# A change to a kernel

A Trainium2 kernel in raw Bass. Each change is traced through the code before it is run; then its result is given, and at the end why.

## The inputs

From the reference program:

~~~python
D_MODEL = 2048
BATCH = 1
SEQ = 256
DEPTH = 2
CHUNK = 64
N_MIXERS = 2
N_GDN_LAYERS = (DEPTH + 1) // 2
N_S5_LAYERS = DEPTH // 2
GDN_K_HEADS = 16
GDN_V_HEADS = 32
GDN_HEAD_K = 128
GDN_HEAD_V = 128
GDN_CONV = 4
GDN_KEY_DIM = GDN_K_HEADS * GDN_HEAD_K
GDN_VAL_DIM = GDN_V_HEADS * GDN_HEAD_V
GDN_CONV_DIM = 2 * GDN_KEY_DIM + GDN_VAL_DIM
GDN_PROJ_DIM = GDN_CONV_DIM + GDN_VAL_DIM + 2 * GDN_V_HEADS
S5_GROUP_CH = 16
S5_GROUPS = D_MODEL // S5_GROUP_CH
S5_STATE = 64
FF_DIM = 4 * D_MODEL
PLE_DIM = 256
NORM_EPS = 1e-6
L2_EPS = 1e-6
kernel_name = 'hybrid_gdn_s5_stream_encoder'
~~~

The reference program's inputs, by name, type and shape:

~~~text
x: float32 [1, 256, 2048]
p: float32 [2, 1, 256, 256]
norm_mix: float32 [2, 2048]
norm_mlp: float32 [2, 2048]
norm_ple: float32 [2, 2048]
norm_final: float32 [2048]
gdn_w_in: float32 [1, 2048, 12352]
gdn_conv_w: float32 [1, 4, 8192]
gdn_a_log: float32 [1, 32]
gdn_dt_bias: float32 [1, 32]
gdn_o_norm: float32 [1, 128]
gdn_w_out: float32 [1, 4096, 2048]
s5_w_in: float32 [1, 2048, 2048]
s5_lam_re: float32 [1, 128, 64]
s5_lam_im: float32 [1, 128, 64]
s5_log_step: float32 [1, 128]
s5_b_re: float32 [1, 128, 64, 16]
s5_b_im: float32 [1, 128, 64, 16]
s5_c_re: float32 [1, 128, 16, 64]
s5_c_im: float32 [1, 128, 16, 64]
s5_d: float32 [1, 2048]
s5_w_out: float32 [1, 2048, 4096]
mlp_w_up: float32 [2, 2048, 8192]
mlp_w_down: float32 [2, 8192, 2048]
ple_w_proj: float32 [2, 256, 2048]
ple_w_gate: float32 [2, 2048, 2048]
~~~

## The kernel

This version passes the check below. Parts that the changes do not touch are left out, as marked.

~~~python
import math
from contextlib import ExitStack
import concourse.bass as bass
from concourse import mybir
ALU = mybir.AluOpType
ACT = mybir.ActivationFunctionType
F32 = mybir.dt.float32
F32R = mybir.dt.float32r
def span(x, n):
    return slice(x, x + n) if isinstance(x, int) else bass.ds(x, n)
P = 128
NT = 256
# ... lines 13 to 15 left out
KH = 16
# ... lines 17 to 22 left out
V_MIX, V_MLP, V_PLE, V_FIN, V_D = 0, 32, 64, 96, 112
H_BETA, H_NGC, H_BHALF, H_BEXP, H_KD, H_COLS = 0, 4, 8, 12, 14, 16
# ... lines 25 to 39 left out
def trunk(nc, t, out):
    with ExitStack() as ctx:
        S = Sems(nc, ctx)
        def sb(name, shape, dt=F32, scope=ctx):
            return scope.enter_context(nc.sbuf_tensor(name, shape, dt))
        bank = [ctx.enter_context(nc.psum_tensor(f"bank{i}", [P, 512], F32)) for i in range(8)]
        acc = bank[0:2]
        A, B, C, Dk, E, F = bank[2:8]
# ... lines 48 to 67 left out
        ga = sb("ga", [P, 12, 64], F32, g4)
# ... lines 69 to 84 left out
        ident, ones = consts[:, 0:128], consts[:, 128:256]
# ... lines 86 to 89 left out
        def gs(name, shape, dt=F32):
            return sb(name, shape, dt, g1)
        masks = gs("masks", [P, 5, P])
        U, SAME, M16N, ML1, ML2 = (masks[:, i, :] for i in range(5))
        conv_w = gs("conv_w", [P, 4, 64])
        gt = gs("gt", [P, KH, H_COLS])
# ... lines 96 to 101 left out
        g0.close()
        pre = gs("pre", [P, 4, NT + 4])
        y = gs("y", [P, 4, NT])
        z = gs("z", [P, 2, NT])
# ... lines 106 to 118 stand in the diff
            return sb(name, shape, dt, g2)
        raw.append(ls("raw3", [P, KT * P]))
        h = ls("h", [P, KT, NT])
        sqb = ls("sqb", [P, 2, NT])
# ... lines 123 to 208 left out
        def split_lo(eng, n, q, slot, par):
            eng.wait_ge(S("hi_ready"), 4 * n + q + 1)
            c = slice(q * QK * P, (q + 1) * QK * P)
            eng.tensor_tensor(w_lo[par][:, c], raw[slot][:, c], w_hi[par][:, c].bitcast(F32),
                              ALU.subtract).then_inc(S("lo_ready"), 1)
# ... lines 214 to 225 left out
        def half_copy(eng, n_end, tau, par, first=False, later=0):
            eng.wait_ge(S("weights_used"), 4 * n_end + later)
            if not first:
                eng.wait_ge(S("acc_freed"), tau - 1)
            eng.activation(half[:, par, :], acc[par][:, NT:2 * NT], ACT.Copy).then_inc(S("half_copied"), 1)
        def sum_halves(eng, tau, par, dst):
            eng.wait_ge(S("half_copied"), tau + 1)
            eng.tensor_tensor(dst, acc[par][:, 0:NT], half[:, par, :], ALU.add).then_inc(S("acc_freed"), 1)
# ... lines 234 to 240 left out
        def norm_hi(eng, tile, gain):
            eng.activation(act[:, span(tile, 1), 0:NT], h[:, span(tile, 1), :], ACT.Copy,
                           scale=vec[:, span(tile + gain, 1)]).then_inc(S("norm_hi"), 1)
        def norm_lo(eng, k, tile, gain):
            eng.wait_ge(S("norm_hi"), tile + (KT * k + 1))
            eng.scalar_tensor_tensor(act[:, span(tile, 1), NT:2 * NT], h[:, span(tile, 1), :], vec[:, span(tile + gain, 1)],
                                     act[:, span(tile, 1), 0:NT].bitcast(F32), ALU.mult, ALU.subtract).then_inc(S("act_ready"), 1)
# ... lines 248 to 253 left out
        def norm_sum(eng, k):
            eng.wait_ge(S("sq_summed"), KT * (k + 1) + 1)
            eng.matmul(F[:, 0:NT], ones, sqb[:, 0, :], start=True, stop=True).then_inc(S("sq_summed"), 1)
        def norm_root(eng, k):
            eng.wait_ge(S("sq_summed"), 2 + KT * (k + 1))
            eng.activation(rms[:, :], F[:, 0:NT], ACT.Sqrt, scale=1.0 / D, bias=eps[:, 0:1]).then_inc(S("rms_root"), 1)
# ... lines 260 to 306 left out
        def _(sp):
# ... lines 308 to 326 left out
            for c in range(2):
                n = GDN_CHUNKS - 2 + c
                col = 8192 + 256 * (KH - 1) + P * c
# ... lines 330 to 365 left out
            def sub_loads(name, i, j):
                n0 = plan[name][0]
                col = lambda step, off: span(i * step + off, P) if not isinstance(i, int) else slice(i * step + off, i * step + off + P)
# ... lines 369 to 382 left out
                if name[:3] == "ple":
                    if l or not isinstance(i, int) or j >= 2:
                        sp.wait_ge(S("projected"), i * 4 + (16 * l + j - 1))
                    sp.dma_start(wp[:, j % 2, :, :], w_pp_d[l][:, :, col(512, j * P)]).then_inc(S(f"wp_in{j % 2}"), 16)
# ... lines 387 to 425 left out
        def _(pe):
# ... lines 427 to 441 left out
            pe.transpose(F[:, P:P + 64], rows[0:64, 4, :], ident[0:64, 0:64]).then_inc(S("vectors_turned"), 1)
            pe.wait_ge(S("params_in"), 16 * N_PARAMS)
            pe.transpose(A[:, 0:P], rows[:, 0, :], ident).then_inc(S("vectors_turned"), 1)
# ... lines 445 to 464 left out
            def squared_lengths(r):
                pe.wait_ge(S("sq_ready"), r + 1)
                pe.matmul(Dk[:, :], ones, sq[:, :, :].rearrange("p m q -> p (m q)"), start=True, stop=True).then_inc(S("ssum"), 1)
            def key_products(r):
                pe.wait_ge(S("qkn_ready"), r + 1)
                for b in range(2):
                    mm = pe.matmul(F[:, b * P:(b + 1) * P], kq[:, 1, b, :], kq[:, 1, b, :], start=True, stop=True)
                mm.then_inc(S("kk_done"), 1)
            kq = qkn[:, :, :].rearrange("p (a b) q -> p a b q", a=2)
            for n in range(4):
                for q in range(QUARTERS):
# ... lines 476 to 478 left out
                    if n == 2 and q == 1:
                        pe.wait_ge(S("setup_vectors"), 8)
                        pe.transpose(F[0:64, 0:P], ga[:, 0, :], ident).then_inc(S("gc_turned"), 1)
                if n == 1:
# ... lines 483 to 485 left out
                    g_all = ga[:, 8, :]
# ... lines 487 to 493 left out
            def four(bk, lhs, rhs, name, turn_=False):
                for m in range(4):
                    if turn_:
                        mm = pe.transpose(bk[:, m * P:(m + 1) * P], lhs[:, m, :], ident)
# ... lines 498 to 522 stand in the diff
                    four(C, P4T, P4, "power_done")
                    w("o_normed")
# ... lines 525 to 562 stand in the diff
                    for b in range(2):
# ... lines 564 to 601 stand in the diff
                    for hd in range(2):
                        dst = B[:, hd * NT + P:hd * NT + 2 * P]
                        pe.matmul(dst, state[:, hd, :], qeT[:, hd, :], start=True, stop=False)
                        if hd == 0:
                            w("VN_ready", 2, 2)
                        mm = pe.matmul(dst, VN[:, 2 + hd, :], qkT[:, 2 + hd, :], start=False, stop=True)
                    mm.then_inc(S("chunk_done"), 1)
                elif s == 16:
                    w("osq_ready")
                    pe.matmul(E[:, :], ones, osq[:, :, :].rearrange("p m q -> p (m q)"), start=True, stop=True).then_inc(S("osum_done"), 1)
            def head(r, last):
                for s in range(24):
                    if s < 8 or not last:
# ... lines 615 to 617 left out
                    if s == 16 and not last:
                        squared_lengths(r + 1)
                    core(r, s)
                    if s == 21 and not last:
# ... lines 622 to 625 left out
            def turn_p(l):
                pe.wait_ge(S("p_in"), 16 * (l + 1))
                for e in range(2):
                    for b in range(2):
                        mm = pe.transpose(E[:, e * NT + b * P:e * NT + (b + 1) * P], pn[:, b, e * P:(e + 1) * P], ident)
# ... lines 631 to 665 left out
            def outputs(ct, i, j):
# ... lines 667 to 670 left out
                for a in range(4):
                    dst = (C, Dk)[j % 2][:, a * 64:(a + 1) * 64]
# ... lines 673 to 705 left out
            for name, (n0, t0, rounds, chunks, tiles) in plan.items():
# ... lines 707 to 726 left out
                def product_round(i):
                    for j in range(2 if name == "s5out" and isinstance(i, int) else 0, 4):
# ... lines 729 to 732 left out
                        for q in range(QUARTERS):
                            if name in norm_of and j == 0 and isinstance(i, int):
                                pe.wait_ge(S("act_ready"), 1 + KT * norm_of[name] + QK * (q + 1))
                            if name == "gout" and j == 0 and q == 0:
                                pe.wait_ge(S("mid_lo"), 1 + KH)
# ... lines 738 to 777 left out
        def _(se):
# ... lines 779 to 786 left out
            def A_(dst, src, f=ACT.Copy, **kw):
                return se.activation(dst, src, f, **kw)
# ... lines 789 to 797 left out
            for dst, src, name in params:
                se.dma_start(dst, src, allow_slow_non_contiguous=dst.shape[-1] == 1).then_inc(S(name), 16)
            se.wait_ge(S("vectors_turned"), 1)
            link(A_(cf[:, 0:2, :].rearrange("p a b -> p (a b)"), F[:, 0:P]))
            A_(cf[:, 2, :], F[:, P:P + 64], ACT.Exp).then_inc(S("vectors_ready"), 1)
# ... lines 803 to 809 left out
            A_(stat[:, 2:4], stat[:, 0:2], ACT.Sqrt, scale=1.0 / D, bias=eps[:, 0:1]).then_inc(S("x_squared"), 1)
            se.wait_ge(S("vectors_turned"), 2)
            A_(vec[:, :], A[:, 0:P]).then_inc(S("vectors_ready"), 1)
# ... lines 813 to 815 left out
            for kt in range(KT):
                se.wait_ge(S("x_turned"), kt // 2 + 1)
                A_(act[:, kt, 0:NT], (C, Dk, E, F)[kt // 2 % 4][:, (kt % 2) * NT:(kt % 2 + 1) * NT],
                   scale=vec[:, V_MIX + kt:V_MIX + kt + 1]).then_inc(S("x_hi"), 1)
# ... lines 820 to 824 left out
            A_(conv_w[:, :, :].rearrange("p a b -> p (a b)"), A[:, P:3 * P]).then_inc(S("vectors_ready"), 1)
            se.wait_ge(S("ba_done"), 1)
            A_(ba_out[:, :], A[:, :]).then_inc(S("ba_out"), 1)
# ... lines 828 to 833 left out
            A_(gv(0), v[:, :, 0, :], ACT.Exp, scale=-1.0).then_inc(S("setup_functions"), 1)
            se.wait_ge(S("setup_vectors"), 4)
            A_(ga[:, 5, :], ga[:, 4, :], ACT.Exp, scale=-1.0).then_inc(S("setup_functions"), 1)
            se.wait_ge(S("setup_vectors"), 5)
            A_(ga[:, 6, :], ga[:, 5, :], ACT.Ln).then_inc(S("setup_functions"), 1)
# ... lines 839 to 842 left out
            A_(cf[:, 12, :], cf[:, 10, :], ACT.Sin, scale=0.5).then_inc(S("setup_functions"), 1)
            A_(cf[:, 13, :], cf[:, 13, :], ACT.Sin).then_inc(S("setup_functions"), 1)
            for g in range(8):
                se.wait_ge(S("x_turned"), 8 + g + 1)
                se.wait_ge(S("x_squared"), 2)
                A_(h0[:, 2 * g:2 * g + 2, :].rearrange("p k n -> p (k n)"), (C, Dk, E, F)[g % 4][:, :]).then_inc(S("h0_ready"), 1)
            se.wait_ge(S("gc_done"), 1)
            A_(ga[:, 9, :], B[:, 0:64], ACT.Exp).then_inc(S("setup_functions"), 1)
            se.wait_ge(S("setup_vectors"), 8)
            A_(ga[:, 11, :], ga[:, 11, :], ACT.Exp).then_inc(S("setup_functions"), 1)
            def gate_tanh(n, par, src, ready, v_ready, first=False):
# ... lines 854 to 856 left out
                A_(tanh[:, par, :], src, ACT.Tanh, scale=0.5).then_inc(S("tanh_ready"), 1)
            fl = lambda a: a[:, :, :].rearrange("p m q -> p (m q)")
            def squares(r, gated):
                se.wait_ge(S("gated"), gated)
                A_(fl(sq), y[:, 0:2, :].rearrange("p a n -> p (a n)"), ACT.Square).then_inc(S("sq_ready"), 1)
            def inverse_lengths(r, o_too):
                se.wait_ge(S("ssum"), r + 1)
                A_(fl(rn), Dk[:, :], ACT.Ln, scale=0.25, bias=eps[:, 0:1]).then_inc(S("lengths_read"), 1)
# ... lines 865 to 867 left out
                A_(fl(rn), fl(rn), ACT.Exp, scale=-0.5).then_inc(S("qk_inverse"), 1)
                if o_too:
                    o_inverse(r - 1)
            def o_lengths(r):
                se.wait_ge(S("osum_done"), r + 1)
                A_(fl(orn), E[:, :], ACT.Ln, scale=1.0 / (128 * 128), bias=eps[:, 0:1]).then_inc(S("o_log"), 1)
            def o_inverse(r):
                se.wait_ge(S("o_log"), r + 2)
                A_(fl(orn), fl(orn), ACT.Exp, scale=-0.5).then_inc(S("o_inverse"), 1)
            def decays(r):
                if isinstance(r, int) and r == 0:
                    se.wait_ge(S("gc_saved"), 32)
                else:
                    se.wait_ge(S("gcr_in"), 16 * r)
                se.wait_ge(S("hs_ready"), r + 1)
                if not isinstance(r, int) or r:
                    se.wait_ge(S("qkT_ready"), r)
                    se.wait_ge(S("qeT_ready"), r)
                for m in range(4):
                    mm = A_(dec[:, m, :], gcr[:, m, :], ACT.Abs, bias=hs[:, H_NGC + m:H_NGC + m + 1])
                mm.then_inc(S("gc_distance"), 1)
                A_(fl(erow), gcr[:, 2:4, :].rearrange("p m q -> p (m q)"), ACT.Exp).then_inc(S("erow_ready"), 1)
                se.wait_ge(S("gc_distance"), r + 1)
                A_(fl(dec), fl(dec), ACT.Exp, scale=-1.0).then_inc(S("dec_ready"), 1)
            for n in range(3):
                half_copy(se, n + 1, n, n % 2, first=n < 2)
                if n == 0:
                    se.wait_ge(S("gc_turned"), 1)
                    A_(gcT[0:64, :], F[0:64, 0:P]).then_inc(S("gc_turned_out"), 1)
# ... lines 897 to 902 left out
                if n == 2:
                    inverse_lengths(0, False)
                    decays(0)
            se.wait_ge(S("h_saved"), 16)
# ... lines 907 to 962 stand in the diff
                    A_(fl(osq), B[:, :], ACT.Square).then_inc(S("osq_ready"), 1)
                elif s == 21:
                    w("oy_ready")
                    A_(mid[:, span(2 * r, 2), 0:NT] if not isinstance(r, int) else mid[:, 2 * r:2 * r + 2, 0:NT],
                       oy[:, :, :].rearrange("p (a m) q -> p a (m q)", a=2)).then_inc(S("mid_hi"), 1)
            def around(r, s, last):
                n = 6 * r
                if s == 0:
                    half_copy(se, n + 4, n + 3, 1)
                elif s == 1:
                    gate_tanh(n + 2, 0, y[:, 2, :], "conv_done", 4 * r + 3)
                elif s == 4:
                    half_copy(se, n + 5, n + 4, 0)
# ... lines 976 to 983 stand in the diff
                    return
                if s == 10:
                    gate_tanh(n + 5, 1, y[:, 0, :], "conv_done", 4 * r + 5)
# ... lines 987 to 995 stand in the diff
                elif s == 17:
                    gate_tanh(n + 7, 1, z[:, 1, :], "acc_freed", n + 8)
                elif s == 20:
                    half_copy(se, n + 9, n + 8, 0)
            def head(r, last):
                for s in range(24):
                    ahead = {17: (17, 18, 19), 18: (), 19: ()}
                    for s_ in ahead.get(s, (s,)):
                        if s_ >= 8 and last:
                            continue
                        c, q = s_ // 4, s_ % 4
                        m = 5 + c
                        if last and c == 1:
# ... lines 1009 to 1020 stand in the diff
                            o_inverse(r)
                        else:
                            inverse_lengths(r + 1, True)
# ... lines 1024 to 1036 left out
            def tile_post(name, i, j, tj):
                n0, t0, rounds, chunks, tiles = plan[name]
                tau = i * tiles + (t0 + tj)
                half_copy(se, i * 4 + (n0 + j + 1), tau, tj % 2, later=3 if name == "s5out" and isinstance(i, int) and j == 0 else 0)
# ... lines 1041 to 1044 left out
                elif name[:3] == "ple":
                    se.wait_ge(S("scaled"), i * 4 + (scaled_before[name] + j + 1))
                    A_(tanh[:, j % 2, :], summed[:, j % 2, :], ACT.Tanh, scale=0.5).then_inc(S("gate_tanh"), 1)
                elif name == "s5out" and j % 2:
                    se.wait_ge(S("acc_freed"), tau + 1)
                    A_(tanh[:, 1, :], summed[:, 1, :], ACT.Tanh, scale=0.5).then_inc(S("glu_tanh"), 1)
# ... lines 1051 to 1054 left out
            def unit_out(v):
# ... lines 1056 to 1058 left out
                A_(b_out[:, :], C[:, :]).then_inc(S("b_copied"), 1)
# ... lines 1060 to 1099 left out
            def gelu(step, ct, j):
                if step == 0:
# ... lines 1102 to 1104 left out
                    A_(gl[:, 0, :], (C, Dk)[j % 2][:, 0:NT], ACT.Square, scale=math.sqrt(0.044715)).then_inc(S("gelu_sq"), 1)
                elif step == 1:
                    se.wait_ge(S("gelu_arg"), ct + 1)
                    A_(gl[:, 0, :], gl[:, 1, :], ACT.Tanh, scale=math.sqrt(2 / math.pi)).then_inc(S("gelu_tanh"), 1)
            def s5_hi(ct, i, j):
                se.wait_ge(S("z_turned"), ct + 1)
                A_(mid[:, idx(ct), 0:NT].rearrange("p o (c t) -> p (o c) t", t=4), (E, F)[j % 2][:, 0:NT].rearrange("p (t c) -> p c t", t=4),
                   scale=0.5).then_inc(S("s5_hi"), 1)
# ... lines 1113 to 1130 left out
            for name, (n0, t0, rounds, chunks, tiles) in plan.items():
                last_phase = name == list(plan)[-1]
                if name[:3] == "ple":
                    l = int(name[3])
                    if l:
                        se.wait_ge(S("p_turned"), 2)
                        A_(pT[:, :, :].rearrange("p e n -> p (e n)"), E[:, :]).then_inc(S("pT_ready"), 1)
# ... lines 1138 to 1155 left out
                def product_round(i):
                    for j in range(4):
# ... lines 1158 to 1160 left out
                        if name == "ple0" and j == 0 and isinstance(i, int):
                            se.wait_ge(S("p_turned"), 1)
                            A_(pT[:, :, :].rearrange("p e n -> p (e n)"), E[:, :]).then_inc(S("pT_ready"), 1)
# ... lines 1164 to 1375 left out
        def _(ve):
# ... lines 1377 to 1383 left out
            TT, TS, STT = ve.tensor_tensor, ve.tensor_scalar, ve.scalar_tensor_tensor
            ve.wait_ge(S("lam_in"), 16 * LAM_PARAMS)
            ve.tensor_copy(rows[0:64, 4, :].rearrange("p (g q) -> p g q", g=2),
                           ls2[0:64, 0:2].unsqueeze(2).to_broadcast([64, 2, 64])).then_inc(S("steps_ready"), 1)
# ... lines 1388 to 1415 left out
            for kt in range(KT):
                ve.wait_ge(S("x_hi"), 2 * (kt // 2) + 2)
                STT(act[:, kt, NT:2 * NT], (C, Dk, E, F)[kt // 2 % 4][:, (kt % 2) * NT:(kt % 2 + 1) * NT],
                    vec[:, V_MIX + kt:V_MIX + kt + 1], act[:, kt, 0:NT].bitcast(F32), ALU.mult,
                    ALU.subtract).then_inc(S("act_ready0"), 1)
            ve.wait_ge(S("ba_out"), 1)
            TT(ba_hl[:, :, 1, :], ba_w.rearrange("p (k n) -> p k n", k=KT), ba_hl[:, :, 0, :].bitcast(F32),
               ALU.subtract).then_inc(S("ba_lo"), 1)
# ... lines 1424 to 1435 left out
            STT(ga[:, 4, :], ga[:, 3, :], -1.0, ga[:, 3, :], ALU.mult, ALU.max).then_inc(S("setup_vectors"), 1)
# ... lines 1437 to 1444 left out
            TS(ga[:, 5, :], ga[:, 5, :], 1.0, None, ALU.add).then_inc(S("setup_vectors"), 1)
# ... lines 1446 to 1449 left out
            link(STT(c_(8), c_(4), -1.0, c_(4), ALU.mult, ALU.max))
            link(TS(c_(8), c_(8), 1.0, None, ALU.is_lt))
            link(TT(c_(7), c_(7), c_(5), ALU.subtract))
# ... lines 1453 to 1456 left out
            link(STT(ga[:, 7, :], ga[:, 3, :], 0.0, ga[:, 6, :], ALU.max, ALU.add))
            STT(gv(8), gv(7), -1.0, abias[:, 2, :].unsqueeze(1).to_broadcast([P, 2, 32]), ALU.mult,
                ALU.mult).then_inc(S("setup_vectors"), 1)
            for q in range(QUARTERS):
                split_lo(ve, 2, q, 2, 0)
# ... lines 1462 to 1464 left out
            link(STT(c_(12), c_(12), -2.0, c_(13), ALU.mult, ALU.add))
# ... lines 1466 to 1477 left out
            link(TT(c_(8), c_(12), c_(1), ALU.mult))
            link(TT(c_(6), c_(6), c_(8), ALU.subtract))
            TT(s_(4), c_(6), c_(5), ALU.mult).then_inc(S("setup_vectors"), 1)
            ve.wait_ge(S("setup_functions"), 8)
# ... lines 1482 to 1488 stand in the diff
                for b in bs:
                    at = col + 2 * b if len(bs) == 2 else col
                    last = ve.tensor_copy(gt[:, :, at:at + 2], ga[:, i, 32 * b:32 * b + 32].rearrange("p (i h) -> p i h", h=2))
            link(last)
# ... lines 1493 to 1495 left out
            def gate(n, par, dst):
                ve.wait_ge(S("tanh_ready"), n + 1)
                STT(dst, tanh[:, par, :], 1.0, dst, ALU.add, ALU.mult).then_inc(S("gated"), 1)
            def take(n, j):
                sum_halves(ve, n, n % 2, pre[:, j, 3:NT + 3])
            def conv(hd, n, j):
                fi = 4 * hd + j
                tile = (hd, hd + 16, 2 * hd + 32, 2 * hd + 33)[j]
                at = span(tile, 1) if not isinstance(tile, int) else slice(tile, tile + 1)
                ve.tensor_copy(conv_f[:, j, :].unsqueeze(2), conv_w[:, :, at]).then_inc(S("taps_ready"), 1)
                ve.wait_ge(S("acc_freed"), n + 1)
                ve.wait_ge(S("taps_ready"), fi + 1)
                TS(y[:, j, :], pre[:, j, 0:NT], conv_f[:, j, 0:1], None, ALU.mult).then_inc(S("tap_added"), 1)
                for k in range(1, 4):
                    ve.wait_ge(S("tap_added"), 3 * fi + k)
                    ins = STT(y[:, j, :], pre[:, j, k:k + NT], conv_f[:, j, k:k + 1], y[:, j, :], ALU.mult, ALU.add)
                    ins.then_inc(S("tap_added" if k < 3 else "conv_done"), 1)
            def gate(n, par, dst):
                ve.wait_ge(S("tanh_ready"), n + 1)
                STT(dst, tanh[:, par, :], 1.0, dst, ALU.add, ALU.mult).then_inc(S("gated"), 1)
            fl = lambda a: a[:, :, :].rearrange("p m q -> p (m q)")
            def scalars(r):
                at = span(r, 1) if not isinstance(r, int) else slice(r, r + 1)
                ve.tensor_copy(hs[:, :].unsqueeze(1), gt[:, at, :]).then_inc(S("hs_ready"), 1)
            def unit_qk(r):
                ve.wait_ge(S("qk_inverse"), r + 1)
                STT(fl(qkn), y[:, 0:2, :].rearrange("p a n -> p (a n)"), 0.5, fl(rn), ALU.mult,
                    ALU.mult).then_inc(S("qkn_ready"), 1)
            def key_matrix(r):
# ... lines 1525 to 1527 left out
                for m in range(4):
                    b = m // 2
                    last = STT(Mp[:, m, :], F[:, b * P:(b + 1) * P], hs[:, H_BETA + m:H_BETA + m + 1], dec[:, m, :],
                               ALU.mult, ALU.mult)
# ... lines 1532 to 1537 stand in the diff
                conv(0, n, n)
                if n < 2:
                    for q in range(QUARTERS):
                        split_lo(ve, n + 3, q, (n + 3) % 3, (n + 3) % 2)
                    gate(n, n % 2, y[:, n, :])
                else:
                    unit_qk(0)
            ve.wait_ge(S("h_saved"), 16)
# ... lines 1546 to 1589 stand in the diff
                elif s == 19:
                    w("o_inverse")
                    TT(fl(oy), B[:, :], fl(orn), ALU.mult).then_inc(S("o_normed"), 1)
                    w("o_normed", 1, 2)
                    STT(fl(oy), fl(oy), onorm[:, 0:1], z[:, :, :].rearrange("p a n -> p (a n)"), ALU.mult,
                        ALU.mult).then_inc(S("oy_ready"), 1)
                elif s == 22:
                    w("mid_hi")
# ... lines 1598 to 1606 stand in the diff
                    conv(r, n + 3, 3)
                elif s == 6:
                    sum_halves(ve, n + 4, 0, z[:, 0, :])
                    gate(n + 3, 1, y[:, 3, :])
                elif s == 8:
                    if last:
                        sum_halves(ve, n + 5, 1, z[:, 1, :])
                    else:
                        take(n + 5, 0)
                elif s == 9:
                    gate(n + 4, 0, z[:, 0, :])
                    if last:
                        gate(n + 5, 1, z[:, 1, :])
                    else:
                        conv(r + 1, n + 5, 0)
                if last:
# ... lines 1623 to 1630 stand in the diff
                elif s == 14:
                    gate(n + 6, 0, y[:, 1, :])
                elif s == 16:
                    sum_halves(ve, n + 7, 1, z[:, 1, :])
                elif s == 18:
                    gate(n + 7, 1, z[:, 1, :])
                elif s == 20:
# ... lines 1638 to 1654 stand in the diff
            def times_rms(tau, a, count):
                ve.wait_ge(S("acc_freed"), tau + 1)
                TT(summed[:, a, :], summed[:, a, :], rms[:, :], ALU.mult).then_inc(S("scaled"), 1)
                ve.wait_ge(S("scaled"), count)
            def tile_post(name, i, j, tj):
# ... lines 1660 to 1662 left out
                if name[:2] == "up":
# ... lines 1664 to 1667 left out
                    STT(normed[:, a, :], summed[:, a, :], 0.0, summed[:, a, :], ALU.max, ALU.mult).then_inc(S("hidden"), 1)
                    ve.wait_ge(S("hidden_hi"), i * 4 + tile)
                    TT(mid[:, span(i * 4 + j, 1), NT:2 * NT], normed[:, a, :],
                       mid[:, span(i * 4 + j, 1), 0:NT].bitcast(F32), ALU.subtract).then_inc(S("hidden_lo"), 1)
                elif name[:3] == "ple":
# ... lines 1673 to 1678 left out
                    STT(normed[:, a, :], tanh[:, a, :], 1.0, (C, Dk)[a][:, 0:NT], ALU.add, ALU.mult).then_inc(S("proj_read"), 1)
                    ve.wait_ge(S("proj_read"), 1 + ct + 1)
                    hv = h[:, span(i * 4 + j, 1), :]
                    STT(hv, normed[:, a, :], 0.5, hv, ALU.mult, ALU.add).then_inc(S("h_updated"), 1)
                elif name == "s5out":
# ... lines 1684 to 1686 left out
                    if a:
# ... lines 1688 to 1690 left out
                        STT(normed[:, 0, :], tanh[:, 1, :], 1.0, summed[:, 0, :], ALU.add, ALU.mult).then_inc(S("glu_ready"), 1)
                        ve.wait_ge(S("glu_ready"), 1 + pair + 1)
                        hv = h[:, span(i * 2 + j // 2, 1), :]
                        STT(hv, normed[:, 0, :], 0.5, hv, ALU.mult, ALU.add).then_inc(S("h_updated"), 1)
# ... lines 1695 to 1705 left out
            def gelu(step, ct, j):
                if step == 0:
                    ve.wait_ge(S("gelu_sq"), ct + 1)
                    STT(gl[:, 1, :], gl[:, 0, :], 1.0, (C, Dk)[j % 2][:, 0:NT], ALU.add, ALU.mult).then_inc(S("gelu_arg"), 1)
                else:
# ... lines 1711 to 1713 left out
                    STT(z5[:, j % 2, :], gl[:, 0, :], 1.0, (C, Dk)[j % 2][:, 0:NT], ALU.add, ALU.mult).then_inc(S("z_ready"), 1)
            def s5_lo(ct, j):
                ve.wait_ge(S("s5_hi"), ct + 1)
                tok = lambda a: a.rearrange("p o (c t) -> p (o c) t", t=4)
                STT(tok(mid[:, idx(ct), NT:2 * NT]), (E, F)[j % 2][:, 0:NT].rearrange("p (t c) -> p c t", t=4), 0.5, tok(mid[:, idx(ct), 0:NT]).bitcast(F32), ALU.mult,
                    ALU.subtract).then_inc(S("s5_lo"), 1)
# ... lines 1720 to 1726 left out
            def s5_tile(i, j):
# ... lines 1728 to 1730 left out
                split = lambda q: split_lo(ve, ct + (n0 + 4), q, j, j % 2) if ahead(i, j, 2) else None
# ... lines 1732 to 1745 left out
                TT(st[:, :, 1, :], in_cos[:, :, 1, :], in_sin[:, :, 0, :], ALU.subtract).then_inc(S("st_ready"), 1)
                split(2)
                ve.wait_ge(S("st_ready"), ct + 1)
                for pr in range(4):
                    decay = s5v[:, 0, idx(ct * 4 + pr)].to_broadcast([P, 64])
                    for e in range(2):
                        last = ve.tensor_tensor_scan(st[:, pr, e, :], decay, st[:, pr, e, :], 0.0, ALU.mult, ALU.add)
                last.then_inc(S("scanned"), 1)
# ... lines 1754 to 1817 left out
def _constants():
    import numpy as np
    i = np.arange(P)
    row, col = i[:, None], i[None, :]
# ... lines 1822 to 1845 left out
~~~

## The check

Each version is built for the chip and then run in the instruction-level simulator with its race detector on. The run must end, and the outputs must be finite and agree with the reference within bounds. A version can fail by a data race, a semaphore race, a deadlock, NaN or inf, wrong values, a read of memory that it has not written, or a refusal by the build. The simulator fills memory that was never written with NaN and refuses most reads of bytes that still belong to an earlier tile.

## Change 1, to the kernel above

~~~diff
--- before.py
+++ after.py
@@ -106,13 +106,15 @@
         conv_f = gs("conv_f", [P, 4, 4])
         hs = gs("hs", [P, H_COLS])
         T = [gs(f"T{i}", [P, 4, P]) for i in range(4)]
-        qkn, qkT, dec, Mp, L1, L2, RT, Vb = (gs(n, [P, 4, P]) for n in ("qkn", "qkT", "dec", "Mp", "L1", "L2", "RT", "Vb"))
-        Kbe, kd, qeT, erow, state = (gs(n, [P, 2, P]) for n in ("Kbe", "kd", "qeT", "erow", "state"))
+        qkn, qkT, dec, Mp, L1, RT, Vb = (gs(n, [P, 4, P]) for n in ("qkn", "qkT", "dec", "Mp", "L1", "RT", "Vb"))
+        kd, qeT, erow, state = (gs(n, [P, 2, P]) for n in ("kd", "qeT", "erow", "state"))
         gcr = gs("gcr", [P, 4, P])
         g1.close()
+        second_half = lambda t_, m: t_[:, m, :].rearrange("p (i h q) -> p i h q", i=2, h=2)[:, :, 1, :]
+        packed = lambda t_, m: t_[:, :, :].rearrange("p m q -> p (m q)")[:, 64 * m:64 * m + 64]
         P2, P8, WT, osq, oy = (T[0],) * 5
         rn, Pm, P4, Dm = (T[1],) * 4
-        sq, PT, P4T, nW = (T[2],) * 4
+        sq, PT, P4T = (T[2],) * 3
         P2T, VN, orn = (T[3],) * 3
         g2 = ExitStack()
         def ls(name, shape, dt=F32):
@@ -498,25 +500,20 @@
                     else:
                         mm = pe.matmul(bk[:, m * P:(m + 1) * P], lhs[:, m, :], rhs[:, m, :], start=True, stop=True)
                 mm.then_inc(S(name), 1)
-            corner = lambda t_, m, cols: t_[:, :, :].rearrange("p m q -> p (m q)")[0:64, 64 * m:64 * m + cols]
             def core(r, s):
                 w = lambda name, k=1, o=1: pe.wait_ge(S(name), k * r + o)
                 if s == 0:
                     w("P_ready")
-                    four(A, Pm, None, "PT_turned", True)
+                    w("PT_ready")
+                    four(C, PT, Pm, "power_done")
                 elif s == 1:
-                    w("power_out", 4, 1)
-                    four(C, PT, Pm, "power_done")
-                    four(F, Pm, PT, "power_done")
-                elif s == 2:
-                    w("power_out", 4, 2)
+                    w("power_out", 3, 1)
                     w("RT_ready", 7, 1)
                     four(A, P2, RT, "R_done")
                     w("transposed_out", 2, 1)
                     four(C, P2T, P2, "power_done")
-                    four(F, P2, P2T, "power_done")
-                elif s == 3:
-                    w("power_out", 4, 3)
+                elif s == 2:
+                    w("power_out", 3, 2)
                     w("RT_ready", 7, 2)
                     four(A, P4, RT, "R_done")
                     w("transposed_out", 2, 2)
@@ -525,38 +522,35 @@
                     for b in range(2):
                         mm = pe.matmul(B[:, b * P:(b + 1) * P], kq[:, 1, b, :], kq[:, 0, b, :], start=True, stop=True)
                     mm.then_inc(S("qk_done"), 1)
-                elif s == 4:
-                    w("power_out", 4, 4)
+                elif s == 3:
+                    w("power_out", 3, 3)
                     w("RT_ready", 7, 3)
                     four(A, P8, RT, "R_done")
                     w("o_log")
-                    for b in range(2):
-                        mm = pe.transpose(E[:, b * P:(b + 1) * P], kq[:, 1, b, :], ident)
-                    mm.then_inc(S("kv_turned"), 1)
+                    pe.transpose(E[:, 0:P], kq[:, 1, 0, :], ident).then_inc(S("kv_turned"), 1)
+                elif s == 4:
+                    w("RT_ready", 7, 4)
+                    w("L_ready")
+                    four(A, L1, RT, "X_done")
                 elif s == 5:
-                    w("RT_ready", 7, 4)
-                    four(C, RT, None, "D_turned", True)
-                    w("L_ready", 2, 1)
-                    four(A, L1, RT, "X_done")
-                elif s == 6:
                     w("Dm_ready", 3, 1)
                     w("WT_ready", 3, 1)
                     four(C, Dm, WT, "R_done")
+                elif s == 6:
+                    w("RT_ready", 7, 5)
+                    for m in range(4):
+                        mm = pe.matmul(A[0:96, 64 * m:64 * m + 64], Mp[:, m, 0:96], second_half(RT, m), start=True, stop=True)
+                    mm.then_inc(S("X_done"), 1)
                 elif s == 7:
-                    w("RT_ready", 7, 5)
-                    four(A, RT, None, "D_turned", True)
-                    w("L_ready", 2, 2)
-                    four(F, L2, RT, "X_done")
-                elif s == 8:
                     w("Dm_ready", 3, 2)
                     w("WT_ready", 3, 2)
-                    four(C, Dm, WT, "R_done")
-                elif s == 9:
+                    for m in range(4):
+                        mm = pe.matmul(C[0:96, 64 * m:64 * m + 64], Dm[:, m, 0:96], packed(WT, m), start=True, stop=True)
+                    mm.then_inc(S("R_done"), 1)
+                elif s == 8:
                     w("RT_ready", 7, 6)
-                    four(A, RT, None, "D_turned", True)
                     for m in range(4):
-                        mm = pe.matmul(F[:, 64 * m:64 * m + 64], Mp[64:128, m, :], RT[64:128, m, 64:128],
-                                       start=True, stop=True)
+                        mm = pe.matmul(A[0:64, 64 * m:64 * m + 64], Mp[:, m, 0:64], RT[:, m, 64:128], start=True, stop=True)
                     mm.then_inc(S("X_done"), 1)
                     pe.wait_ge(S("gated"), 6 * r + 4)
                     w("lengths_read")
@@ -564,38 +558,34 @@
                         for hd in range(2):
                             mm = pe.transpose(Dk[:, (2 * b + hd) * P:(2 * b + hd + 1) * P], y[:, 2 + hd, b * P:(b + 1) * P], ident)
                     mm.then_inc(S("kv_turned"), 1)
-                elif s == 10:
+                elif s == 9:
                     w("Dm_ready", 3, 3)
                     w("WT_ready", 3, 3)
                     for m in range(4):
-                        mm = pe.matmul(C[:, 64 * m:64 * m + 64], corner(Dm, m, P), corner(WT, m, 64), start=True, stop=True)
+                        mm = pe.matmul(C[0:64, 64 * m:64 * m + 64], Dm[:, m, 0:64], packed(WT, m), start=True, stop=True)
                     mm.then_inc(S("R_done"), 1)
-                elif s == 11:
+                elif s == 10:
                     w("RT_ready", 7, 7)
-                    w("sides_ready", 5, 3)
+                    w("sides_ready", 3, 2)
                     for hd in range(2):
                         mm = pe.matmul(A[:, hd * P:(hd + 1) * P], RT[:, hd, :], Vb[:, hd, :], start=True, stop=True)
                     mm.then_inc(S("chunk_done"), 1)
-                    w("sides_ready", 5, 1)
-                    for hd in range(2):
-                        mm = pe.matmul(F[:, hd * P:(hd + 1) * P], Kbe[:, hd, :], RT[:, 2 + hd, :], start=True, stop=True)
-                    mm.then_inc(S("chunk_done"), 1)
-                elif s == 12:
+                elif s == 11:
                     w("VN_ready", 2, 1)
-                    w("sides_ready", 5, 2)
                     for hd in range(2):
                         mm = pe.matmul(C[:, hd * P:(hd + 1) * P], kd[:, hd, :], VN[:, hd, :], start=True, stop=True)
                     mm.then_inc(S("chunk_done"), 1)
                     w("qkT_ready")
                     for hd in range(2):
                         mm = pe.matmul(B[:, hd * NT:hd * NT + P], VN[:, hd, :], qkT[:, hd, :], start=True, stop=True)
+                elif s == 12:
+                    w("sides_ready", 3, 3)
+                    pe.matmul(F[:, 0:NT], kq[:, 1, 1, :], state[:, :, :].rearrange("p h v -> p (h v)"), start=True,
+                              stop=True).then_inc(S("chunk_done"), 1)
                 elif s == 13:
-                    w("sides_ready", 5, 5)
-                    w("sides_ready", 5, 4)
+                    w("Vb_less")
                     for hd in range(2):
-                        dst = A[:, (2 + hd) * P:(3 + hd) * P]
-                        pe.matmul(dst, RT[:, 2 + hd, :], Vb[:, 2 + hd, :], start=True, stop=False)
-                        mm = pe.matmul(dst, nW[:, hd, :], state[:, hd, :], start=False, stop=True)
+                        mm = pe.matmul(A[:, (2 + hd) * P:(3 + hd) * P], RT[:, 2 + hd, :], Vb[:, 2 + hd, :], start=True, stop=True)
                     mm.then_inc(S("chunk_done"), 1)
                 elif s == 14:
                     w("qeT_ready")
@@ -907,56 +897,45 @@
             def core(r, s):
                 w = lambda name, k=1, o=1: se.wait_ge(S(name), k * r + o)
                 col = lambda c: hs[:, c:c + 1]
-                corners = lambda t_: fl(t_)[0:64, 0:256]
+                by_half = lambda a: a[:, 0:NT].rearrange("p (m j q) -> p m j q", m=4, j=2)
                 if s == 0:
-                    w("PT_turned")
-                    A_(fl(PT), A[:, :]).then_inc(S("power_out"), 1)
+                    w("mid_lo")
+                    w("power_done", 3, 1)
+                    A_(fl(P2), C[:, :]).then_inc(S("power_out"), 1)
                 elif s == 1:
-                    w("mid_lo")
-                    w("power_done", 5, 1)
-                    A_(fl(P2), C[:, :]).then_inc(S("power_out"), 1)
+                    w("power_done", 3, 2)
+                    A_(fl(P4), C[:, :]).then_inc(S("power_out"), 1)
                 elif s == 2:
-                    w("power_done", 5, 3)
-                    A_(fl(P4), C[:, :]).then_inc(S("power_out"), 1)
+                    w("power_done", 3, 3)
+                    A_(fl(P8), C[:, :]).then_inc(S("power_out"), 1)
                 elif s == 3:
-                    w("power_done", 5, 5)
-                    A_(fl(P8), C[:, :]).then_inc(S("power_out"), 1)
-                elif s == 4:
                     w("kv_turned", 2, 1)
-                    for hd in range(2):
-                        mm = A_(Kbe[:, hd, :], E[:, P:2 * P], scale=col(H_BEXP + hd))
-                    mm.then_inc(S("sides_ready"), 1)
                     for hd in range(2):
                         mm = A_(kd[:, hd, :], E[:, 0:P], scale=col(H_KD + hd))
                     mm.then_inc(S("sides_ready"), 1)
-                elif s == 5:
-                    w("D_turned", 3, 1)
-                    A_(fl(Dm), C[:, :]).then_inc(S("Dm_ready"), 1)
+                elif s == 4:
                     w("X_done", 3, 1)
                     A_(fl(WT), A[:, :]).then_inc(S("WT_ready"), 1)
+                elif s == 6:
+                    w("X_done", 3, 2)
+                    A_(fl(WT)[0:96, 0:NT], A[0:96, 0:NT]).then_inc(S("WT_ready"), 1)
                 elif s == 7:
-                    w("D_turned", 3, 2)
-                    A_(fl(Dm), A[:, :]).then_inc(S("Dm_ready"), 1)
-                    w("X_done", 3, 2)
-                    A_(fl(WT), F[:, :]).then_inc(S("WT_ready"), 1)
-                elif s == 9:
-                    w("D_turned", 3, 3)
-                    A_(corners(Dm).rearrange("p (m q) -> p m q", m=4),
-                       A[0:64, :].rearrange("p (m q) -> p m q", m=4)[:, :, 0:64]).then_inc(S("Dm_ready"), 1)
+                    w("R_done", 6, 5)
+                    for j in range(2):
+                        mm = A_(RT[64 * j:64 * j + 32, :, 64 * j + 32:64 * j + 64], by_half(C)[64 * j:64 * j + 32, :, j, :], scale=-1.0)
+                    mm.then_inc(S("RT_ready"), 1)
+                elif s == 8:
                     w("X_done", 3, 3)
-                    A_(corners(WT), F[0:64, 0:256]).then_inc(S("WT_ready"), 1)
-                elif s == 10:
+                    A_(fl(WT)[0:64, 0:NT], A[0:64, 0:NT]).then_inc(S("WT_ready"), 1)
                     w("kv_turned", 2, 2)
                     for m in range(4):
                         mm = A_(Vb[:, m, :], Dk[:, m * P:(m + 1) * P], scale=col(H_BHALF + m))
                     mm.then_inc(S("sides_ready"), 1)
+                elif s == 9:
                     w("R_done", 6, 6)
                     A_(RT[0:64, :, 64:128], C[0:64, 0:256].rearrange("p (m q) -> p m q", m=4), scale=-1.0).then_inc(S("RT_ready"), 1)
                 elif s == 11:
                     w("chunk_done", 5, 2)
-                    A_(fl(nW)[:, 0:256], F[:, 0:256], scale=-1.0).then_inc(S("sides_ready"), 1)
-                elif s == 12:
-                    w("chunk_done", 5, 3)
                     A_(fl(state), C[:, 0:256]).then_inc(S("sides_ready"), 1)
                 elif s == 14:
                     w("chunk_done", 5, 5)
@@ -976,8 +955,8 @@
                 elif s == 6:
                     gate_tanh(n + 3, 1, y[:, 3, :], "conv_done", 4 * r + 4)
                 elif s == 8:
+                    half_copy(se, n + 6, n + 5, 1)
                     gate_tanh(n + 4, 0, z[:, 0, :], "acc_freed", n + 5)
-                    half_copy(se, n + 6, n + 5, 1)
                     if last:
                         gate_tanh(n + 5, 1, z[:, 1, :], "acc_freed", n + 6)
                 if last:
@@ -987,9 +966,9 @@
                 elif s == 12:
                     half_copy(se, n + 7, n + 6, 0)
                 elif s == 13:
-                    decays(r + 1)
                     gate_tanh(n + 6, 0, y[:, 1, :], "conv_done", 4 * r + 6)
                 elif s == 15:
+                    decays(r + 1)
                     squares(r + 1, n + 7)
                 elif s == 16:
                     half_copy(se, n + 8, n + 7, 1)
@@ -1009,12 +988,8 @@
                             split_hi(se, GDN_CHUNKS, q, 0, landed_before(GDN_CHUNKS), par=0)
                         else:
                             split_hi(se, 6 * r + m, q, m % 3, 2 * r + m // 3 + 1, par=m % 2)
-                    if s in (0, 4, 12, 16, 20):
-                        around(r, s, last)
-                        core(r, s)
-                    else:
-                        core(r, s)
-                        around(r, s, last)
+                    around(r, s, last)
+                    core(r, s)
                     if s == 17:
                         if last:
                             o_lengths(r)
@@ -1482,7 +1457,7 @@
             link(ve.tensor_copy(ga[:, 0, :], B[:, 0:64]))
             TS(ga[:, 1, :], ga[:, 0, :], -1.0, None, ALU.mult)
             TT(ga[:, 11, :], B[:, 64:128], ga[:, 0, :], ALU.subtract).then_inc(S("setup_vectors"), 1)
-            TT(ga[:, 10, :], ga[:, 2, :], ga[:, 9, :], ALU.mult)
+            STT(ga[:, 10, :], ga[:, 2, :], -1.0, ga[:, 9, :], ALU.mult, ALU.mult)
             link(TS(ga[:, 4, :], ga[:, 2, :], 0.5, None, ALU.mult))
             ve.wait_ge(S("setup_functions"), 9)
             for col, i, bs in ((H_BETA, 2, (0, 1)), (H_NGC, 1, (0, 1)), (H_BHALF, 4, (0, 1)), (H_BEXP, 10, (1,)), (H_KD, 11, (0,))):
@@ -1532,6 +1507,8 @@
                 last.then_inc(S("M_ready"), 1)
                 ve.wait_ge(S("M_ready"), r + 1)
                 TT(Pm[:, :, :], Mp[:, :, :], M16N.unsqueeze(1).to_broadcast([P, 4, P]), ALU.mult).then_inc(S("P_ready"), 1)
+                ve.wait_ge(S("P_ready"), r + 1)
+                ve.transpose(fl(PT), fl(Pm)).then_inc(S("PT_ready"), 1)
             scalars(0)
             for n in range(3):
                 take(n, n)
@@ -1546,44 +1523,52 @@
             key_matrix(0)
             def core(r, s):
                 w = lambda name, k=1, o=1: ve.wait_ge(S(name), k * r + o)
-                if s == 0:
-                    w("power_out", 4, 1)
-                    TT(RT[:, :, :], PT[:, :, :],
-                       ident.unsqueeze(1).to_broadcast([P, 4, P]), ALU.add).then_inc(S("RT_ready"), 1)
-                elif s == 1:
-                    w("power_done", 5, 2)
-                    ve.tensor_copy(fl(P2T), F[:, :]).then_inc(S("transposed_out"), 1)
-                    TT(L1[:, :, :], Mp[:, :, :], ML1.unsqueeze(1).to_broadcast([P, 4, P]), ALU.mult).then_inc(S("L_ready"), 1)
-                elif s in (2, 3, 4):
-                    i = s - 1
+                def add_to_R(i):
                     w("R_done", 6, i)
                     w("RT_ready", 7, i)
                     TT(fl(RT), A[:, :], fl(RT), ALU.add).then_inc(S("RT_ready"), 1)
-                    if s == 2:
-                        w("power_done", 5, 4)
-                        ve.tensor_copy(fl(P4T), F[:, :]).then_inc(S("transposed_out"), 1)
-                    if s == 3:
-                        TT(L2[:, :, :], Mp[:, :, :], ML2.unsqueeze(1).to_broadcast([P, 4, P]), ALU.mult).then_inc(S("L_ready"), 1)
-                elif s in (6, 8):
-                    i = 4 if s == 6 else 5
-                    w("R_done", 6, i)
-                    w("RT_ready", 7, i)
-                    TT(fl(RT), fl(RT), C[:, :], ALU.subtract).then_inc(S("RT_ready"), 1)
-                elif s == 7:
-                    w("erow_ready")
-                    w("qkn_ready")
-                    TT(qeT[:, :, :], qkn[:, 1:2, :].to_broadcast([P, 2, P]), erow[:, :, :], ALU.mult).then_inc(S("qeT_ready"), 1)
-                elif s == 9:
+                if s == 0:
+                    w("power_done", 3, 1)
+                    ve.transpose(fl(P2T), C[:, :]).then_inc(S("transposed_out"), 1)
+                elif s == 1:
+                    add_to_R(1)
+                    w("power_done", 3, 2)
+                    ve.transpose(fl(P4T), C[:, :]).then_inc(S("transposed_out"), 1)
+                elif s == 2:
+                    TT(L1[:, :, :], Mp[:, :, :], ML1.unsqueeze(1).to_broadcast([P, 4, P]), ALU.mult).then_inc(S("L_ready"), 1)
+                    add_to_R(2)
+                elif s == 3:
                     w("qk_done")
                     qk = B[:, 0:256].rearrange("p (b q) -> p b q", b=2).unsqueeze(2).to_broadcast([P, 2, 2, P])
                     bh = lambda a: a[:, :, :].rearrange("p (b h) q -> p b h q", b=2)
                     TT(bh(qkT), bh(dec), qk, ALU.mult).then_inc(S("qk_decay"), 1)
-                elif s == 10:
+                    w("erow_ready")
+                    w("qkn_ready")
+                    TT(qeT[:, :, :], qkn[:, 1:2, :].to_broadcast([P, 2, P]), erow[:, :, :], ALU.mult).then_inc(S("qeT_ready"), 1)
                     w("qk_decay")
                     TT(qkT[:, :, :], qkT[:, :, :], U.unsqueeze(1).to_broadcast([P, 4, P]), ALU.mult).then_inc(S("qkT_ready"), 1)
-                elif s == 11:
+                    add_to_R(3)
+                    w("RT_ready", 7, 4)
+                    ve.transpose(fl(Dm), fl(RT)).then_inc(S("Dm_ready"), 1)
+                elif s == 5:
+                    w("R_done", 6, 4)
+                    w("RT_ready", 7, 4)
+                    TT(fl(RT), fl(RT), C[:, :], ALU.subtract).then_inc(S("RT_ready"), 1)
+                    w("RT_ready", 7, 5)
+                    ve.transpose(fl(Dm), fl(RT)).then_inc(S("Dm_ready"), 1)
+                elif s == 7:
+                    w("RT_ready", 7, 6)
+                    ve.transpose(Dm[32:64, :, 0:32], RT[0:32, :, 32:64]).then_inc(S("Dm_ready"), 1)
+                elif s == 10:
                     w("chunk_done", 5, 1)
                     ve.tensor_copy(fl(VN)[:, 0:256], A[:, 0:256]).then_inc(S("VN_ready"), 1)
+                elif s == 12:
+                    w("chunk_done", 5, 3)
+                    w("sides_ready", 3, 2)
+                    for hd in range(2):
+                        last_ = STT(Vb[:, 2 + hd, :], F[:, hd * P:(hd + 1) * P], hs[:, H_BEXP + hd:H_BEXP + hd + 1],
+                                    Vb[:, 2 + hd, :], ALU.mult, ALU.add)
+                    last_.then_inc(S("Vb_less"), 1)
                 elif s == 13:
                     w("chunk_done", 5, 4)
                     ve.tensor_copy(fl(VN)[:, 256:512], A[:, 256:512]).then_inc(S("VN_ready"), 1)
@@ -1598,9 +1583,12 @@
                     at = span(2 * r, 2) if not isinstance(r, int) else slice(2 * r, 2 * r + 2)
                     TT(mid[:, at, NT:2 * NT], oy[:, :, :].rearrange("p (a m) q -> p a (m q)", a=2),
                        mid[:, at, 0:NT].bitcast(F32), ALU.subtract).then_inc(S("mid_lo"), 1)
-            def around(r, s, last):
+            def before(r, s, last):
                 n = 6 * r
-                if s == 1:
+                if s == 0:
+                    ve.wait_ge(S("PT_ready"), r + 1)
+                    TT(RT[:, :, :], PT[:, :, :], ident.unsqueeze(1).to_broadcast([P, 4, P]), ALU.add).then_inc(S("RT_ready"), 1)
+                elif s == 1:
                     gate(n + 2, 0, y[:, 2, :])
                     take(n + 3, 3)
                 elif s == 4:
@@ -1623,8 +1611,6 @@
                     return
                 if s == 11:
                     gate(n + 5, 1, y[:, 0, :])
-                    ve.wait_ge(S("sides_ready"), 5 * r + 3)
-                    scalars(r + 1)
                 elif s == 12:
                     take(n + 6, 1)
                     conv(r + 1, n + 6, 1)
@@ -1638,17 +1624,28 @@
                     take(n + 8, 2)
                 elif s == 21:
                     key_matrix(r + 1)
+            def after(r, s):
+                if s == 12:
+                    ve.wait_ge(S("Vb_less"), r + 1)
+                    ve.wait_ge(S("sides_ready"), 3 * r + 3)
+                    scalars(r + 1)
                 elif s == 22:
-                    conv(r + 1, n + 8, 2)
+                    conv(r + 1, 6 * r + 8, 2)
             def head(r, last):
                 for s in range(24):
-                    if s < 8 or not last:
-                        m = 5 + s // 4
-                        split_lo(ve, 6 * r + m, s % 4, 0 if last and m == 6 else m % 3, m % 2)
+                    split = s < 8 or not last
+                    m = 5 + s // 4
+                    quarter = lambda: split_lo(ve, 6 * r + m, s % 4, 0 if last and m == 6 else m % 3, m % 2)
+                    if split and s != 12:
+                        quarter()
                     if s == 19 and not last:
                         unit_qk(r + 1)
+                    before(r, s, last)
                     core(r, s)
-                    around(r, s, last)
+                    if not last:
+                        after(r, s)
+                    if split and s == 12:
+                        quarter()
             with ve.Fori(0, KH - 1) as r:
                 head(r, False)
             head(KH - 1, True)
~~~

### Trace

1. Hunks in order.
 - Buffers: L2, Kbe and nW go; `second_half` and `packed` are added. T[0] serves P2/P8/WT/osq/oy, T[1] rn/Pm/P4/Dm, T[2] sq/PT/P4T, T[3] P2T/VN/orn.
 - TensorE core: the transposes into A and F go, power products use C alone, and the later levels use 96 or 64 rows of A and C. F holds keys × state at s 12.
 - ScalarE core: copies renumbered, partial WT copies, RT written at s 7 and s 9. `decays` moves to s 15, and `around` always precedes `core`.
 - Setup: ga[:,10] is negated.
 - VectorE: `ve.transpose` makes PT, P2T, P4T and Dm. `Vb_less` is new, `around` splits into `before` and `after`, and `scalars(r + 1)` moves to the end of s 12.

2. Counts per round.
 - power_done: s 0, 1, 2 = 3. power_out: 3. transposed_out: 2.
 - RT_ready: `before` s 0 = 1; add_to_R gives 2, 3, 4; VectorE s 5 = 5; ScalarE s 7 = 6 and s 9 = 7.
 - R_done: s 1, 2, 3, 5, 7, 9 = 6. X_done: s 4, 6, 8. Dm_ready: VectorE s 3, 5, 7. WT_ready: 3.
 - sides_ready: kd 1, Vb 2, state 3. chunk_done: s 10, 11, 12, 13, 14 = 5.
 Their printed multipliers (3, 2, 7, 6, 5) match for r = 0, 7 and 15.

3. Do 32×32 block transposes suffice? The Trainium skill says a VectorE transpose works on 32×32 blocks only. Pm is masked by M16N, which the name and the doubling to P8 suggest is 16-blocks, though the mask's lines are left out. P2 and P4 keep that support. At s 3 RT has 16-blocks and at s 5 it has 32-blocks, so full block transposes give Dm. After s 7 the only new block the next level needs in Dm is the transpose of RT[0:32, 32:64], and `ve.transpose(Dm[32:64, :, 0:32], RT[0:32, :, 32:64])` puts it in place. The arithmetic holds.

4. Do partial rows read garbage? At s 6 `fl(WT)[0:96, 0:NT]` is written, while s 7 contracts all 128 rows of `packed(WT, m)`. Rows 96–127 still hold finite s 4 values, and Dm[96:128, 0:96] is zero because Dm is 32-block diagonal. At s 9 Dm[64:128, 0:64] is zero likewise. The unmasked parts of Mp reach only outputs that are never copied: `by_half(C)[64 * j:64 * j + 32, :, j, :]` takes rows 0–31 for j = 0 and rows 64–95 for j = 1. No fault.

5. State algebra. Formerly A accumulated RT·Vb plus nW·state. Now Vb[2+hd] gains F·H_BEXP, with H_BEXP negated in ga[:,10], and then one product by RT. These are equal by linearity. Kbe was the only other visible user of H_BEXP and it is gone.

6. s 0, bank C. TensorE runs `four(C, PT, Pm, "power_done")`, raising power_done to 3r+1. ScalarE: `w("power_done", 3, 1)`, then `A_(fl(P2), C[:, :])`. VectorE: `w("power_done", 3, 1)`, then `ve.transpose(fl(P2T), C[:, :])`. Does anything put one read after the other? ScalarE's other wait is `w("mid_lo")`, count r+1, which concerns T[0] from the round before. VectorE's preceding instructions are the PT_ready wait and the RT addition. VectorE does not wait on power_out here, and ScalarE never waits on transposed_out. Both reads are released by the same increment and cover all 128 partitions and 512 columns.

7. Are two reads harmless? The Trainium skill's PSUM page says two different engines on one bank and quadrant at once collide, ScalarE read against VectorE read included, and that colliding readers mostly get wrong data. Before the change the readers were apart: ScalarE took P2 from C and VectorE took P2T from F. The old arrangement of setup agrees: VectorE waits `x_hi` for `2 * (kt // 2) + 2`, so for kt = 0 it waits until ScalarE has finished both tiles of that bank, although its data need only one. This one stays open as a fault.

8. s 1 repeats it. Power_done 3r+2 releases ScalarE's `A_(fl(P4), C[:, :])`. VectorE does add_to_R(1) first, on A, then waits on the same count and transposes C. The addition makes overlap less sure but orders nothing. At s 2 only ScalarE reads C.

9. Write-after-read on C. TensorE s 1 waits power_out 3r+1 and transposed_out 2r+1 before overwriting C. s 2 waits power_out 3r+2 and transposed_out 2r+2. s 5 follows WT_ready, which ScalarE raises after copying P8; s 7 follows RT_ready 5; s 9 follows RT_ready 6; s 11 follows RT_ready 7. For the next round, s 12's sides_ready 3 covers ScalarE's state read. All ordered.

10. Bank A. s 1, 2, 3 and 4 wait RT_ready 1 to 4, after each VectorE add. s 6 follows WT_ready 1, s 8 WT_ready 2 and s 10 WT_ready 3. s 13 follows VN_ready 1. Ordered.

11. Bank F and qkn. key_matrix reads F before P_ready. s 12 writes F, VectorE reads it after chunk_done 3, and key_products of the next round waits qkn_ready, raised by VectorE at s 19. Ordered.

12. RT and Dm across engines. ScalarE's RT write at s 7 follows R_done 5, which TensorE issued after Dm_ready 2, so VectorE's read of RT has ended. VectorE's Dm write at s 7 follows RT_ready 6, hence R_done 5, so TensorE's read of Dm has ended.

13. Deadlock through the moved `scalars`. ScalarE s 15 `decays` needs hs_ready r+2. VectorE raises it after Vb_less and sides_ready 3r+3, and the latter is ScalarE s 11. VectorE's `take(n + 6, 1)` needs ScalarE's half_copy at s 12. VectorE's late quarter at s 12 belongs to chunk 6r+8, while half_copy at s 16 covers chunk 6r+7, so there is a lead. No cycle in the printed lines.

14. T[2]. PT is written at s 21 over sq. That follows unit_qk's qk_inverse, hence ssum, so TensorE has read sq.

15. Weighing. Counts, algebra and other reuse hold. The unordered ScalarE and VectorE reads of bank C at s 0 recur every round from r = 0, with s 1 second. The forecast is a PSUM bank conflict at the first s 0. The main doubt is whether the detector counts two reads as a conflict, since the data themselves are only read.

Verdict before the run: it fails with a data race (chance of passing: 37 in 100).

### Result

The version failed with a data race.

~~~text
PsumBankConflict: PSUM bank conflict (core 0): Activation READ(bank4) and the earlier DVE READ(bank4) both use PSUM bank 4, partitions 0-31, and nothing orders them: the earlier instruction is DVE instruction #157 and engine Activation is only synchronized with DVE instructions through #154.
Prior Instruction I-12486 : DVE StreamTranspose wait:S[power_done]>=R[DVE_tmp_12483] out=[dt.float32@T3_set:[[512, 128], [1, 512]]] in=[dt.float32@bank4_set:[[512, 128], [1, 512]]]  update:S[transposed_out]++1
Current Instruction I-7815 : ACT Activation wait:S[power_done]>=R[Activation_tmp_7812] out=[dt.float32@T0_set:[[512, 128], [1, 512]]] in=[dt.float32@bank4_set:[[512, 128], [1, 512]], 0, 1, 0] func=ActivationFunctionType.Copy  update:S[power_out]++1
~~~

## Trying a fix

Step 6 found it: Activation's read of bank4 is `A_(fl(P2), C[:, :])`, the earlier DVE read `ve.transpose(fl(P2T), C[:, :])`. Both wait only power_done; DVE #157 lies past the #154 ScalarE knows. VectorE must wait power_out instead, at s 1 too (step 8).

~~~diff
--- before.py
+++ after.py
@@ -1529,9 +1529,9 @@
                     TT(fl(RT), A[:, :], fl(RT), ALU.add).then_inc(S("RT_ready"), 1)
                 if s == 0:
-                    w("power_done", 3, 1)
+                    w("power_out", 3, 1)
                     ve.transpose(fl(P2T), C[:, :]).then_inc(S("transposed_out"), 1)
                 elif s == 1:
                     add_to_R(1)
-                    w("power_done", 3, 2)
+                    w("power_out", 3, 2)
                     ve.transpose(fl(P4T), C[:, :]).then_inc(S("transposed_out"), 1)
                 elif s == 2:
~~~

ScalarE raises power_out to 3r+1 and 3r+2 after its own read of C, which itself follows power_done, so each transpose comes after both the product and the copy. No count changes. The new waits add a deadlock risk, but ScalarE's printed path to either copy needs nothing that VectorE raises later. The other banks' readers and writers appear ordered. What remains is a fault in a left-out line or in the values, hidden by the early stop. Chance of passing: 85 in 100.

The patched version passed the check.

The run confirms that ordering ScalarE's and VectorE's reads of C clears the check; the patched version was not run on a chip. The patch cures the fault and gives up the overlap of the two reads. Waiting transposed_out in ScalarE could also order them. The s 1 edit was not tested alone. "Both wait only power_done" is false of ScalarE: its branch also has `w("mid_lo")`, which does not order this pair.

## Why change 1 failed

The deciding rule is the one from the Trainium skill's PSUM page that step 7 cites: two engines on one bank and quadrant need an order, even when both only read. Before the change two banks protected these lines: ScalarE read C, and VectorE read F, where a separate product left the transposed power.

A chip would be harmed where the reads overlap: the page measured colliding ScalarE and VectorE reads as raising PSUM_COLLISION and mostly returning wrong data. This kernel's timing on a chip is not run.

The trace in hindsight. Step 1 misnames a bank: the TensorE core transposes that the change removes as whole-bank work were into A (PT_turned, D_turned) and C (D_turned), while F held products, the transposed powers among them. Nothing rests on that slip. Steps 6 and 7 decided the case and hold.

The result settles the doubt in step 15: the detector does count two reads as a conflict. The second site, step 8's P4 read at s 1, got the same wait in the patched version, but no message names it. The patched version also leaves the partial-row reads, state algebra and moved `scalars` of steps 4, 5 and 13 unchanged, so the simulator accepts them.

Step 3 rested on the mask's name, since its lines are left out; step 13 covered printed lines only.

To carry over. When a change makes two engines evacuate one PSUM bank that used to be split over two, check that a semaphore orders the two reads; waits on the same producer increment do not, and read against read collides where both touch the same quadrant.
